# A change to a kernel

A Trainium2 kernel in raw Bass. Each change is traced through the code before it is run; then its result is given, and at the end why.

## The inputs

From the reference program:

~~~python
D_MODEL = 1024
BATCH = 1
SEQ = 1024
DEPTH = 1
HEAD_DIM = 64
ATT_GROUPS = ((128, 1), (512, 4), (2048, 16))
HEADS_PER_GROUP = 4
N_ATT_HEADS = HEADS_PER_GROUP * len(ATT_GROUPS)
ATT_WIDTH = N_ATT_HEADS * HEAD_DIM
ATT_MERGED = HEADS_PER_GROUP * HEAD_DIM
BLK = 128
POOL_WINDOWS = (2, 4, 8, 16)
POOL_GROUP_WIDTH = 3 * D_MODEL // 16
POOL_WIDTH = POOL_GROUP_WIDTH * len(POOL_WINDOWS)
D_FF = 4 * D_MODEL
N_IN = 3 * ATT_WIDTH + POOL_WIDTH + 2 * D_MODEL
NORM_EPS = 1e-6
ALIBI_MAX_BIAS = 8.0
GRID_W = 64
N_ATT_HEADS_2 = 8
ATT_HEAD_DIM = 64
D_ATT = N_ATT_HEADS_2 * ATT_HEAD_DIM
WIN_H_MAX = 8
WIN_W = 16
Q_BLOCK_W = 16
KV_BLOCK_W = Q_BLOCK_W + WIN_W
N_COL_BLOCKS = GRID_W // Q_BLOCK_W
D_REC = D_MODEL
N_REC_BLOCKS = 16
REC_BLOCK = D_REC // N_REC_BLOCKS
CONV_W = 4
LRU_C = 8.0
N_DIR = 2
D_FF_2 = 4 * D_MODEL
EPS = 1e-6
D_IN = 3 * D_ATT + 2 * D_REC + 2 * D_MODEL
SPLITS = [int(v) for v in np.cumsum([D_ATT, D_ATT, D_ATT, D_REC, D_REC, D_MODEL])]
def setup_inputs(seed=0):
    out = dict(first_inputs(seed))
    for name, value in second_inputs(seed + 1).items():
        if name != "x":
            out[name + "_2"] = value
    return out
def setup_inputs(seed=0):
    import zlib
    import numpy as np
    out = dict(_drawn_inputs(seed))
    spreads = {}
    factors = {'norm_mix_g': 4.162, 'norm_mlp_g': 3.072, 'rpb_2': 64.0, 'b_rg_a_2': 8.0, 'b_rg_i_2': 8.0}
    for name, (base, spread) in spreads.items():
        noise = np.random.default_rng([zlib.crc32(name.encode()), seed]).standard_normal(out[name].shape)
        drawn = base * np.exp(spread * noise) if base else spread * noise
        out[name] = __import__('jax').numpy.asarray(drawn.astype(out[name].dtype))
    for name, factor in factors.items():
        out[name] = (out[name] * factor).astype(out[name].dtype)
    return out
~~~

## The kernel

This version passes the check below. Parts that the changes do not touch are left out, as marked.

~~~python
from contextlib import ExitStack
import numpy as np
import concourse.bass as bass
from concourse import mybir
F32 = mybir.dt.float32
FR = mybir.dt.float32r
ALU = mybir.AluOpType
ACT = mybir.ActivationFunctionType
AXX = mybir.AxisListType.X
P = 128
S = 1024
D = 1024
# ... lines 13 to 81 left out
def build(nc, xT, wstream, wproj, wff1, wff2, vecs, consts, mask2, bias2, outT, x2, hres, hff, proj, gates):
    ctx = ExitStack()
    with ctx:
# ... lines 85 to 553 left out
                    gate_store(2 * k + 3)
                if k + 1 < N_PAIR1:
                    load_unit(sp, 2 * k + 8, 0)
                gate_store(2 * k + 4)
                if k + 1 < N_PAIR1:
                    load_unit(sp, 2 * k + 9, 1)
            load_unit(sp, 18, 0)
            gate_store(N_GATE - 1)
            sp.wait_ge(s_mm, N_GATE)
            for n in range(3):
                gate_load("p", n, n)
            load_unit(sp, 19, 1)
            for n in range(3, 6):
                gate_load("p", n, n)
            for n in range(2):
                gate_load("a", n, 6 + n)
            for u in range(20, 23):
                load_unit(sp, u, u % 2)
            for j in range(4):
                sp.wait_ge(sem("s_prod"), j + 1)
                gate_load("a", j + 2, j)
                load_unit(sp, 23 + j, (23 + j) % 2)
            for j in (4, 5):
                sp.wait_ge(sem("s_prod"), j + 1)
                gate_load("a", j + 2, j)
            load_unit(sp, 27, 1)
            for n in range(2):
                sp.wait_ge(sem("s_mrg"), n + 1)
                gate_load("p", 6 + n, 6 + n)
            for u in (28, 29):
                load_unit(sp, u, u % 2)
            out_stage(1, xT)
            mlp(1)
            sp.wait_ge(sem("s_r6lo"), NKT)
            for u in range(2):
                load_unit(sp, STAGES["att2"].u + u, u)
            units(STAGES["att2"].u + 2, STAGES["att2"].u + 4)
            load_unit(sp, STAGES["att2"].u + 4, 0)
            for k in range(KT):
                sp.wait_ge(sem("s_nrm"), k + 1)
                sp.dma_start(x2[k * P:(k + 1) * P], res[:, k]).then_inc(sem("s_res" if k < 2 else "s_stored"), 16)
            load_unit(sp, STAGES["att2"].u + 5, 1)
            sp.wait_ge(sem("s_stored"), 16 * (KT - 2))
            for o in range(3):
                sp.dma_start(braw[:, 2 * o:2 * o + 2], bias2[0, :, 2 * o:2 * o + 2]).then_inc(sem(f"s_braw{o}"), 16)
            sp.wait_ge(sem("s_nle"), 2 * KT)
            sp.wait_ge(sem("s_ebc"), 3)
            sp.dma_start(msk[:], mask2).then_inc(sem("s_cst"), 16)
            units(STAGES["att2"].u + 6, STAGES["out2"].u + 2)
            out_stage(2, x2)
            mlp(2)
            for c in range(2):
                for k in range(KT):
                    sp.wait_ge(sem("s_nrm"), KT * (c + 1) + k + 1)
                    sp.dma_start(outT[k * P:(k + 1) * P, half(c)], res[:, k, half(c)]).then_inc(sem("s_stored"), 16)
            sp.wait_ge(sem("s_stored"), 16 * (KT - 2) + 32 * KT)
        def tile_of(idx):
            return idx % 2, idx // 2
        def window_of(i):
            return i % 2, i // 2
        def has_prev(g, i):
            return (g == 0 and i > 0) or (g == 1 and i % 2 == 1)
        def stat(x, b, j):
            p, idx = divmod(j, UNITS_PER_PAIR)
            hh, i = tile_of(idx)
            c = 32 * (p // 2) + 4 * i + 2 * (p % 2) + hh if b == 1 else j
            return x[:, c:c + 1]
        def width(b, j):
            p, idx = divmod(j, UNITS_PER_PAIR)
            if b == 2:
                return 384
            return 256 if has_prev(p // 2, tile_of(idx)[1]) else 128
        VB = {1: 2, 2: 4}
        NP_ = {1: N_PAIR1, 2: N_PAIR2}
        V_STEP = {1: 5, 2: 3}
        OP_STEP = 4
        J2, C2 = N_PAIR1 * UNITS_PER_PAIR, 2 * N_PAIR1
        STEPS_PER_PAIR = 8
        NS1 = N_PAIR1 * STEPS_PER_PAIR
        END1 = NS1 + 4
        def fill_of(b, s):
            if b == 2:
                return 18 if s < NP_[b] * STEPS_PER_PAIR else 24
            return 12 if s < 40 else 6
        def unit_at(b, s):
            n0 = 48 * AHEAD + (PREFILL if b == 1 else 0) + sum(fill_of(b, i) for i in range(s))
            m = (n0 + fill_of(b, s)) // 48 - 1
            return m if m >= AHEAD and n0 < 48 * (m + 1) else None
        def unit_of(m):
            return divmod(m, 3)[::-1] if m < 3 * N_PAIR2 else ("extra", m - 3 * N_PAIR2)
        def score_operand(b, p, n):
            if b == 1:
                return qkv1[:, p % 2, n + 1], qk1h[p][n][:], qk1l[:, p % 2, n + 1]
            hi = att2_lo[:, 2 + n] if p == 0 else (att2_lo if n else att2_hi)[:, p]
            return qk2[:, p % 2, n], hi, qk2l[:, p % 2, n]
        def probs(b, j):
            return pt1[:, j % 4] if b == 1 else pt2[j % 4][:]
        def operands_split(b, p, n):
            return (2 * N_PAIR1 if b == 2 else 0) + 2 * p + n + 1
        def scored_unit(s):
            m = unit_at(2, s) if s >= 0 else None
            which, p = unit_of(m) if m is not None else (None, None)
            return (p, which - 1) if which in (1, 2) else None
        def att_unit(which, p):
            return 3 * p + which
        def done_before(s, n):
            return unit_at(1, s - n) if s >= n else None
        def next_operand(s, at):
            p, q = divmod(s, STEPS_PER_PAIR)
            if p + 2 == N_PAIR1:
                at += 1
            return (p + 1, q - at) if p + 1 < N_PAIR1 and at <= q < at + 2 else None
        @block.gpsimd
        def _(pool):
            nc.gpsimd.memset(ones[:], 1.0).then_inc(sem("s_pc"), 1)
            nc.gpsimd.memset(mhalf[:], -0.5).then_inc(sem("s_pc"), 1)
            def end_power(b, c):
                pool.wait_ge(sem("s_ms"), 2 * (b - 1) + c + 2)
                n = 2 if b == 1 else 1
                nc.gpsimd.tensor_tensor(er[:, c, 0:n].rearrange("p a i -> p (a i)"),
                                        em[:, c, 0:n].rearrange("p a i -> p (a i)"), mhalf[:, 0:4 * n], ALU.pow
                                        ).then_inc(sem("s_rstd"), 1)
            pool.wait_ge(sem("s_pc"), 2)
            pool.wait_ge(sem("s_ms"), 1)
            nc.gpsimd.tensor_tensor(rstd[:], ms[:], mhalf[:], ALU.pow).then_inc(sem("s_rstd"), 1)
            pool.wait_ge(sem("s_rb"), 1)
            pool.wait_ge(sem("s_prod1"), 7 * LASTP + 3)
            nc.gpsimd.memset(win[:, :, 0:PADL], 0.0).then_inc(sem("s_win"), 1)
            nwin = [1]
            def windows(t):
                if t:
                    pool.wait_ge(sem("s_pooled"), t)
                z = zf[:, t]
                for lv in range(LEVELS[t]):
                    dst, src, shift = win[:, lv % 2], win[:, 1 - lv % 2], 1 << lv
                    pool.wait_ge(sem("s_win"), nwin[0])
                    if lv == 0:
                        nc.gpsimd.tensor_tensor(dst[:, PADL + 1:], z[:, 1:], z[:, 0:S - 1], ALU.add
                                                ).then_inc(sem("s_win"), 1)
                        ins = nc.gpsimd.tensor_tensor(dst[:, PADL:PADL + 1], z[:, 0:1], dst[:, PADL - 1:PADL], ALU.add)
                        nwin[0] += 1
                    elif t in SPLIT_TILES and lv == LEVELS[t] - 1:
                        nc.gpsimd.tensor_tensor(dst[64:, PADL:], src[64:, PADL:], src[64:, PADL - shift:SP_ - shift],
                                                ALU.add).then_inc(sem("s_win"), 1)
                        ins = nc.gpsimd.tensor_copy(dst[0:64, PADL:], src[0:64, PADL:])
                        nwin[0] += 1
                    else:
                        ins = nc.gpsimd.tensor_tensor(dst[:, PADL:], src[:, PADL:], src[:, PADL - shift:SP_ - shift],
                                                      ALU.add)
                    ins.then_inc(sem("s_win"), 1)
                    nwin[0] += 1
                pool.wait_ge(sem("s_win"), nwin[0])
                nc.gpsimd.memset(tick[:], 0.0).then_inc(sem("s_wsum"), 1)
            for t in range(NPOOL):
                pool.wait_ge(sem(f"s_ldz{t % 2}"), 16 * (t // 2 + 1))
                windows(t)
            for c in range(2):
                end_power(1, c)
            pool.wait_ge(sem("s_cst"), 32)
            for j in range(N_PAIR2 * UNITS_PER_PAIR):
                p, idx = divmod(j, UNITS_PER_PAIR)
                hh, i = tile_of(idx)
                hf, n = window_of(i)
                o = (0, 1, 1, 2)[n]
                if idx in (0, 4, 12):
                    pool.wait_ge(sem(f"s_braw{o}"), 16 * (p + 1))
                if j >= 4:
                    pool.wait_ge(sem("s_add"), J2 + j - 3)
                w0 = 0 if hf else 128
                nc.gpsimd.tensor_tensor(bm[:, j % 4], braw[:, 2 * o + hh, w0:w0 + 384], msk[:, 2 * o + hf],
# ... lines 724 to 727 left out
        def _(act):
# ... lines 729 to 804 left out
                    scaled_input(k)
                copy_rb(0)
                for m in (1, 0):
                    gate_tanh(m)
                proj_hi(0, 0)
                proj_hi(0, 1)
                t_hi(T3)
                t_hi(T2)
                proj_hi(0, 2)
                proj_hi(0, 3)
                act.wait_ge(sem("s_gst0"), 16)
                act.wait_ge(sem("s_gst1"), 16)
                t_hi(T4)
                proj_copy(0, 0, 0)
                proj_hi(0, 4)
                proj_copy(0, 1, 1)
                for m in (2, 3):
                    proj_hi(0, m + 3)
                    gate_tanh(m)
            def projections():
                for i in range(LASTP):
                    for n in range(7):
                        if n == 4 or i and n < 2:
                            proj_copy(i, n, n)
                        proj_hi(i + 1, n)
                i = LASTP
                proj_copy(i, 1, 0)
                proj_copy(i, 4, 1)
                proj_copy(i, 0, 3)
                split_hi(act, N_START, 0, N_START // 2, None)
                first_operand_hi(0, 0)
                first_operand_hi(0, 1)
                act.wait_ge(sem("s_prod1"), 7 * N_PROJ)
                split_hi(act, N_START + 1, 1, N_START // 2, None)
            def first_attention():
                s_S, s_max, s_exp, s_T, s_pt, s_pv, s_oev, s_vt, s_vev = [sem(f"s_{x}") for x in (
                    "S", "max", "exp", "T", "pt", "pv", "oev", "vt", "vev")]
                def v_out(n):
                    p, bt = divmod(n, VB[1])
                    act.wait_ge(s_vt, n + 1)
                    if p >= 2:
                        act.wait_ge(s_pv, UNITS_PER_PAIR * (p - 1))
                    nc.scalar.activation(vtok1[:, p % 2, 4 * bt:4 * bt + 4].rearrange("p a c -> p (a c)"),
                                         pa[:, 2], ACT.Copy).then_inc(s_vev, 1)
                def exp(j):
                    w = width(1, j)
                    act.wait_ge(s_max, j + 1)
                    nc.scalar.activation(sm1[:, j % 4, 0:w], sm1[:, j % 4, 0:w], ACT.Exp, bias=stat(negm, 1, j),
                                         accum_out=stat(lsum, 1, j)).then_inc(s_exp, 1)
                def probs_pair(k):
                    w = width(1, 2 * k)
                    act.wait_ge(s_T, 2 * k + 2)
                    if k >= 2:
                        act.wait_ge(s_pv, 2 * k - 2)
                    h = 2 * k % 4
                    nc.scalar.activation(pt1[:, h:h + 2, 0:w], pa[:, 2, 0:2 * w].rearrange("p (h w) -> p h w", h=2),
                                         ACT.Copy).then_inc(s_pt, 2)
                def o_out(c):
                    p, chunk = divmod(c, 2)
                    act.wait_ge(s_pv, UNITS_PER_PAIR // 2 * (c + 1))
                    if c in (8, 10):
                        act.wait_ge(sem("s_gst0" if c == 8 else "s_gst1"), 16 * 7)
                    src = pa[:, 3]
                    dil = DIL[p // 2]
                    dst = og[:, p]
                    if dil > 1:
                        zc = dil // 2
                        dst = dst.rearrange("p (l z) -> p z l", z=dil)[:, zc * chunk:zc * chunk + zc]
                        src = src.rearrange("p (z l) -> p z l", z=zc)
                    else:
                        dst = dst[:, chunk * HC:(chunk + 1) * HC]
                    nc.scalar.activation(dst, src, ACT.Copy).then_inc(s_oev, 1)
                def unit_hi(m):
                    split_hi(act, m + 2, m % 2, (m + 2) // 2, m + 1)
                act.wait_ge(sem("s_fc"), 3 * N_PROJ)
                for n in range(VB[1]):
                    v_out(n)
                for s in range(END1):
                    p, q = divmod(s, STEPS_PER_PAIR)
                    if p + 1 < N_PAIR1 and V_STEP[1] <= q < V_STEP[1] + VB[1]:
                        v_out(VB[1] * (p + 1) + q - V_STEP[1])
                    if 2 <= s < NS1 + 2:
                        probs_pair(s - 2)
                    for hh in range(2):
                        if s < NS1:
                            exp(2 * s + hh)
                        if hh == 0 and s >= 7 and (s - 7) % 4 == 0:
                            o_out((s - 7) // 4)
                    if s in PHI_STEPS:
                        pool_hi(PHI_STEPS[s])
                    if next_operand(s, OP_STEP):
                        first_operand_hi(*next_operand(s, OP_STEP))
                    if done_before(s, 1) is not None:
                        unit_hi(done_before(s, 1))
                    if done_before(s, 3) is not None:
                        gate_tanh(done_before(s, 3))
                unit_hi(N_GATE - 1)
                gate_tanh(N_GATE - 1)
            def second_attention():
                st = STAGES["att2"]
                s_S, s_max, s_exp, s_T, s_pt, s_pv, s_oev, s_vt, s_vev = [sem(f"s_{x}") for x in (
                    "S", "max", "exp", "T", "pt", "pv", "oev", "vt", "vev")]
                npair = NP_[2]
                nt = npair * UNITS_PER_PAIR
                def unit_hi(m):
                    u = st.u + m
                    split_hi(act, u + 2, u % 2, (u + 2) // 2, st.t + m + 1)
                def unit_out(m):
                    which, p = unit_of(m)
                    t = st.t + m
                    act.wait_ge(s_mm, t + 1)
                    if which == "extra":
                        e = p
                        if e == EXTRA:
                            act.wait_ge(s_pv, J2 + nt)
                            nc.scalar.activation(zt[:, 0], pair_flat(t), ACT.Tanh, scale=0.5,
                                                 bias=hb[:, 4 + e:5 + e]).then_inc(s_outA, 1)
                            return
                        if e == 0:
                            act.wait_ge(s_vt, C2 + VB[2] * npair)
                        if e == 2:
                            act.wait_ge(s_S, J2 + UNITS_PER_PAIR * (npair - 1))
                        nc.scalar.activation((tg01 if e < 2 else tg23)[:, e % 2], pair_flat(t), ACT.Tanh, scale=0.5,
                                             bias=hb[:, 4 + e:5 + e]).then_inc(s_outA, 1)
                        return
                    if which == 0 and p >= 1:
                        act.wait_ge(s_vt, C2 + VB[2] * p)
                    if which and p >= 2:
                        act.wait_ge(s_S, J2 + UNITS_PER_PAIR * (p - 1))
                    src = pair_flat(t)
                    if which == 0:
                        src = src.rearrange("p (r c) -> p r c", c=64)
                        for n, c0 in enumerate(COL_START):
                            last = nc.scalar.activation(v2[:, n].rearrange("p (r c) -> p r c", c=32),
                                                        src[:, :, c0:c0 + 32], ACT.Identity, bias=V("b_in", 8 + p))
                        last.then_inc(s_outA, 1)
                        return
                    dst = qk2[:, p % 2, which - 1]
                    kw = {"bias": V("b_in", 4 + p)}
                    if which == 1:
                        dst = dst.rearrange("p (n r a) -> p n r a", n=4, a=16)
                        src = src.rearrange("p (r n a) -> p n r a", n=4, a=16)
                        kw = {"bias": q8[p], "scale": 0.125}
                    nc.scalar.activation(dst, src, ACT.Identity, **kw).then_inc(s_outA, 1)
                q8 = [hb[:, p:p + 1] for p in range(4)]
                def operand_hi(p, n):
                    raw, hi, _ = score_operand(2, p, n)
                    act.wait_ge(s_outA, st.a + att_unit(n + 1, p) + 1)
                    if p >= 2:
                        act.wait_ge(s_S, J2 + UNITS_PER_PAIR * (p - 1))
                    nc.scalar.activation(hi, raw, ACT.Copy).then_inc(sem("s_qhi"), 1)
                def v_out(n):
                    p, bt = divmod(n, VB[2])
                    act.wait_ge(s_vt, C2 + n + 1)
                    if n == 0:
                        act.wait_ge(sem("s_res"), 16 * KT + 32)
                    if n == VB[2]:
                        act.wait_ge(sem("s_stored"), 16 * (KT - 2))
                    if p >= 2:
                        act.wait_ge(s_pv, J2 + UNITS_PER_PAIR * (p - 1))
                    nc.scalar.activation(vtok2[:, p % 2, 4 * bt:4 * bt + 4].rearrange("p a c -> p (a c)"),
                                         pa[:, 2], ACT.Copy).then_inc(s_vev, 1)
                def exp(j):
                    act.wait_ge(s_max, J2 + j + 1)
                    nc.scalar.activation(sm2[:, j % 4], sm2[:, j % 4], ACT.Exp, bias=stat(negm, 2, j),
                                         accum_out=stat(lsum, 2, j)).then_inc(s_exp, 1)
                def probs_out(j):
                    act.wait_ge(s_T, J2 + j + 1)
                    if j >= 4:
                        act.wait_ge(s_pv, J2 + j - 3)
                    nc.scalar.activation(pt2[j % 4][:], pa[:, 2, 0:384], ACT.Copy).then_inc(s_pt, 1)
                def o_out(c):
                    p, chunk = divmod(c, 2)
                    act.wait_ge(s_pv, J2 + UNITS_PER_PAIR // 2 * (c + 1))
                    src = pa[:, 3]
                    if p >= 2:
                        act.wait_ge(sem("s_alo"), p + 1)
                    dst = o2[:, p % 2].rearrange("p (f n a) -> p n f a", n=4, a=16)[:, 2 * chunk:2 * chunk + 2]
                    nc.scalar.activation(dst, src.rearrange("p (n f a) -> p n f a", n=2, a=16), ACT.Copy
                                         ).then_inc(s_oev, 1)
# ... lines 985 to 999 left out
                for s in range(ns + 2):
# ... lines 1001 to 1017 left out
                    if s >= 5 and (s - 5) % 4 == 0:
                        o_out((s - 5) // 4)
# ... lines 1020 to 1469 left out
        def _(dve):
# ... lines 1471 to 1716 left out
            def first_attention():
                s_S, s_add, s_max, s_T = sem("s_S"), sem("s_add"), sem("s_max"), sem("s_T")
                def add_max(j):
                    p, idx = divmod(j, UNITS_PER_PAIR)
                    hh, i = tile_of(idx)
# ... lines 1722 to 1728 left out
                    nc.vector.scalar_tensor_tensor(out=sm1[:, j % 4, 0:w], in0=dist,
                                                   scalar=-SLOPE[2 * p + hh] * DIL[g], in1=pa[:, j % 2, c0:c0 + w],
# ... lines 1731 to 2410 left out
        def _(pe):
# ... lines 2412 to 2522 left out
            def attention(b):
# ... lines 2524 to 2576 left out
                def scores(j):
# ... lines 2578 to 2585 left out
                    for n, (q, k) in enumerate(((qh, kh), (ql, kh), (qh, kl))):
                        for hh in range(2):
                            rows = slice(64 * hh, 64 * hh + 64)
                            if n == 0 and j >= 2 and j % ahead == 0:
                                pe.wait_ge(s_add, j0 + j + hh - 1)
                            if b == 1:
                                lhsT = q[rows, i * P:(i + 1) * P]
                                rhs = k[rows, (i + 1) * P - w:(i + 1) * P]
                                out = pa[:, hh, 256 * (i % 2):256 * (i % 2) + w]
                            else:
# ... lines 2596 to 2599 left out
                                out = pa[:, hh, 0:w].rearrange("p (r c) -> p r c", c=32)
# ... lines 2601 to 2612 left out
                def transpose_pair(k):
# ... lines 2614 to 2618 left out
                    for hh in range(2):
                        for a in range(w // P):
                            mm = nc.tensor.transpose(pa[:, 2, hh * w + a * P:hh * w + (a + 1) * P],
                                                     sm[:, (2 * k + hh) % 4, a * P:(a + 1) * P], ident)
                        mm.then_inc(s_T, 1)
                def values(j):
# ... lines 2625 to 2631 left out
                    for a in range(nb):
# ... lines 2633 to 2637 left out
                        for hh in range(2):
                            if a == 0:
                                pe.wait_ge(s_pt, j0 + j + hh + 1)
                            mm = nc.tensor.matmul(pa[64 * hh:64 * hh + 64, 3, (i % 4) * P:(i % 4 + 1) * P],
                                                  vtok[:, p % 2, blk, 64 * hh:64 * hh + 64],
                                                  probs(b, j + hh)[:, a * P:(a + 1) * P], start=(a == 0), stop=(a == nb - 1))
# ... lines 2644 to 2681 left out
                def single_step(s, at):
# ... lines 2683 to 2693 left out
                    for hh in range(2):
                        fill(2, at + cuts[hh], at + cuts[hh + 1])
                        if 1 <= s <= ns:
                            transpose_probs(2 * (s - 1) + hh)
# ... lines 2698 to 3138 left out
~~~

## The check

Each version is built for the chip and then run in the instruction-level simulator with its race detector on. The run must end, and the outputs must be finite and agree with the reference within bounds. A version can fail by a data race, a semaphore race, a deadlock, NaN or inf, wrong values, a read of memory that it has not written, or a refusal by the build. The simulator fills memory that was never written with NaN and refuses most reads of bytes that still belong to an earlier tile.

## Change 1, to the kernel above

~~~diff
--- before.py
+++ after.py
@@ -634,7 +634,7 @@
         def fill_of(b, s):
             if b == 2:
                 return 18 if s < NP_[b] * STEPS_PER_PAIR else 24
-            return 12 if s < 40 else 6
+            return 11 if s < 48 else 6
         def unit_at(b, s):
             n0 = 48 * AHEAD + (PREFILL if b == 1 else 0) + sum(fill_of(b, i) for i in range(s))
             m = (n0 + fill_of(b, s)) // 48 - 1
~~~

### Trace

1. One hunk. `fill_of(1, s)` goes from 12 for s<40 and 6 after, to 11 for s<48 and 6 after. It feeds `unit_at(1, s)` and so `done_before`, which places `unit_hi` and `gate_tanh` in ACT's stream, and it places the fill matmuls in PE's. No buffer, shape or bank is resized. The semaphores touched by position are those of gate units, weight halves and gate stores (`s_mm`, `s_gst0`, `s_gst1`).

2. Sizes. `N_ATT_HEADS` is 12, two heads to a pair, so `N_PAIR1` = 6, `NS1` = 48, `END1` = 52. Does the total survive? Before: 40·12 + 12·6 = 552. After: 48·11 + 4·6 = 552. The totals agree, so no fill is lost or added.

3. `AHEAD`, `PREFILL` and `N_GATE` sit in left-out lines, but printed lines fix them.
   - SP stores gates up to `2 * k + 4` = 14 at k=5, then `gate_store(N_GATE - 1)`, so `N_GATE` = 16.
   - ACT runs `for m in (1, 0): gate_tanh(m)` and `for m in (2, 3)` ahead of the attention, so the loop starts at m=4 and `AHEAD` = 4.
   - `unit_hi(N_GATE - 1)` stands after the loop, so in the passing version unit 15 ends at s=51 and not earlier. That needs 192+PREFILL+552 ≥ 768 and 192+PREFILL+546 < 768, so PREFILL lies in 24..29. The natural value is 24.

4. Unit ends, with PREFILL 24 and unit m ending when 24 + sum reaches 48(m-3).
   - Before: m=4 at s=1, then every 4 steps. m=12 needs 432 and ends at s=33; m=13 at s=37; m=14 at s=43; m=15 at s=51.
   - After: m=4 at s=2 (57≥48), m=5 at 6, m=6 at 10, m=7 at 15, m=8 at 19, m=9 at 23, m=10 at 28, m=11 at 32. For m=12, 24+11·37=431 falls short of 432 and 24+11·38=442 reaches it, so s=37. Then m=13 at 41, m=14 at 45, m=15 at 51 (24+528+24=576).

5. Is any unit skipped by `done_before`? Unit 14 ends at 45, so `unit_hi(14)` runs at s=46 and `gate_tanh(14)` at s=48, both below 52. Unit 15 is served by the two calls after the loop. No step ends two units, since 11<48. Each gate gets exactly one call of each kind, in rising order.

6. Does a wait in ACT's loop depend on a gate that now comes later? `o_out(c)` has `if c in (8, 10): act.wait_ge(sem("s_gst0" if c == 8 else "s_gst1"), 16 * 7)`. It is called when `s >= 7 and (s - 7) % 4 == 0` with c=(s-7)//4, so c=8 at s=39 and c=10 at s=47.

7. What raises `s_gst0` to 112? The body of `gate_store` is left out. The two semaphores alternate by gate: after tanh of gates 1 and 0 ACT waits for 16 on each, and the 16 gates split 8 and 8. A DMA gives 16, so 112 is the seventh store: gate 12 for `s_gst0` (0,2,...,12) and gate 13 for `s_gst1`. SP stores gates in the order 2k+3, 2k+4, so gate 12 is stored at k=4, after gate 11. A store of gate 12 needs the output of `gate_tanh(12)`, written by ACT.

8. Place `gate_tanh(12)`: `done_before(s, 3)` gives the unit ended at s-3.
   - Before: 33+3 = 36, ahead of the wait at s=39.
   - After: 37+3 = 40, behind the wait at s=39.

   ACT is strict FIFO as the Trainium skill's page on ScalarE and PSUM queues says, so the tanh at s=40 cannot run while the sequencer sits at the s=39 wait. Only six even stores (gates 0..10) can have landed, giving `s_gst0` = 96 < 112. The store of gate 12 waits for a tanh that waits for that store.

9. Is the finding sensitive to PREFILL? At 29, unit 12 needs 403 from the fills: 11·37=407, so it ends at s=36 and the tanh falls at s=39. In the body `o_out` stands above the `done_before(s, 3)` lines, so the wait still precedes the tanh. The cycle holds for all of 24..29.

10. The other wait, c=10 at s=47: gate 13 ends at 41 and its tanh is at 44, so that one stays satisfied. Weight loads keep SP's order; `unit_hi` moves with the units. PE's fill uses the same function, and its waits are left out, so nothing further is claimed there.

11. Weighing: totals and coverage close, but ACT at s=39 waits for seven even gate stores while the seventh gate's tanh comes at s=40 in the same queue. This is certain on every schedule and raises no earlier wrong value. The forecast is a deadlock in the first attention, with SP then stuck at the store of gate 12 and the rest behind it.

Verdict before the run: it deadlocks (chance of passing: 4 in 100).

### Result

The version deadlocked.

~~~text
DeadlockException: Deadlock detected!
simulate(): machine quiescent with 10 timeline(s) still parked — deadlock:
  Core 0: ACT waits for SP, SP waits for ACT.
  The program has branches, so an instruction said to be still to come may never run.
  Core 0: ACT is stuck at I-2678 (Activation, kernel.py:876): s_gst0 (Sem120) is 96 and must be >= 112. SP I-491 (DMACopy, kernel.py:479) would add 16, but SP is stuck at it; 1 more instruction would add to it.
  Core 0: SP is stuck at I-491 (DMACopy, kernel.py:479): s_gtanh (Sem118) is 12 and must be >= 13. ACT I-2689 (Activation, kernel.py:748) would add 1, but comes 6 instructions after I-2678, where ACT is stuck; 3 more instructions would add to it.
  Core 0: PE is stuck at I-15723 (EventSemaphore, just before kernel.py:2641): s_oev (Sem188) is 8 and must be >= 9. ACT I-2678 (Activation, kernel.py:876) would add 1, but ACT is stuck at it; 11 more instructions would add to it.
  Core 0: PL is stuck at I-1606 (EventSemaphore, just before kernel.py:691): s_pooled (Sem166) is 4 and must be >= 5. DVE I-8187 (TensorScalarPtr, kernel.py:1558) would add 1, but comes 7 instructions after I-8174, where DVE is stuck; 1 more instruction would add to it.
  Core 0: DVE is stuck at I-8174 (TensorScalarPtr, kernel.py:1729): s_T (Sem185) is 76 and must be >= 77. PE I-15734 (Matmult, kernel.py:2621) would add 1, but
~~~

## Why change 1 failed

Another version passed the same check. Against the failing version:

~~~diff
--- before.py
+++ after.py
@@ -634,7 +634,7 @@
         def fill_of(b, s):
             if b == 2:
                 return 18 if s < NP_[b] * STEPS_PER_PAIR else 24
-            return 11 if s < 48 else 6
+            return 12 if s < 40 else 6
         def unit_at(b, s):
             n0 = 48 * AHEAD + (PREFILL if b == 1 else 0) + sum(fill_of(b, i) for i in range(s))
             m = (n0 + fill_of(b, s)) // 48 - 1
@@ -885,11 +885,11 @@
                         v_out(VB[1] * (p + 1) + q - V_STEP[1])
                     if 2 <= s < NS1 + 2:
                         probs_pair(s - 2)
+                    if s >= 7 and (s - 7) % 4 == 0:
+                        o_out((s - 7) // 4)
                     for hh in range(2):
                         if s < NS1:
                             exp(2 * s + hh)
-                        if hh == 0 and s >= 7 and (s - 7) % 4 == 0:
-                            o_out((s - 7) // 4)
                     if s in PHI_STEPS:
                         pool_hi(PHI_STEPS[s])
                     if next_operand(s, OP_STEP):
~~~

The message reports a cycle: ACT stands at "s_gst0 (Sem120) is 96 and must be >= 112", and SP stands at the DMA that would add 16 because "s_gtanh (Sem118) is 12 and must be >= 13". The increment of `s_gtanh` comes 6 instructions later in ACT's own stream.

ACT's wait is in `o_out(8)`: `if c in (8, 10)` asks for `16 * 7`. It is called at s=39, since (39-7)/4 = 8. The seventh store counted on `s_gst0` is gate 12's, which needs the thirteenth tanh, `gate_tanh(12)`.

That call is placed by `done_before(s, 3)`, so by `fill_of`. With `PREFILL` taken as 24, unit 12 needs 408 fills. At 12 a step it ends at s=33 and its tanh comes at s=36, before the wait. At 11 a step 37 steps give 407, so it ends at s=37 and its tanh comes at s=40, after the wait.

`return 12 if s < 40 else 6` cures this by putting the tanh first again. The wait itself stands in the passing kernel, where the faster early fill protected it.

The rule comes from code and message: a queue cannot pass a wait whose increment depends on a later instruction of that queue. The Trainium skill's PSUM page gives ScalarE a strict FIFO, so a chip would hang too (not run).

The trace in hindsight. The forecast was right. Step 8 decided it: the tanh of gate 12 at s=40 stands behind the wait at s=39, leaving `s_gst0` at 96. The message prints 96 against 112, and `s_gtanh` 12 against 13.

Recounted, unit 12 ends at s=37 (24+11·37=431, 24+11·38=442), and both totals are 552.

Step 3 inferred `AHEAD`, `PREFILL` and `N_GATE` from printed calls, and step 7 inferred the alternation of the store semaphores, since `gate_store` is left out. The result settles the second: the blocked store adds 16 to `s_gst0` and waits for a thirteenth tanh. The exact `PREFILL` stays open, but step 9 shows the cycle for 24 to 29.

`s_oev` at 8 confirms that `o_out(8)` is the blocked call.

To carry over. When a change shifts where paced work falls in a loop, keeping the total is not enough: for each wait at a fixed step, recompute at which step the same queue issues the work that the wait depends on through another engine.
